# A change to a kernel

A Trainium2 kernel in Tile for eight cores. Each change is traced through the code before it is run; then its result is given, and at the end why.

## The reference

~~~python
import math
import jax, jax.numpy as jnp
from jax import lax
import numpy as np
D_MODEL = 1024
BATCH = 1
SEQ = 512
DEPTH = 1
LRU_HEADS = 8
LRU_BLOCK = D_MODEL // 8
D_LRU = LRU_HEADS * LRU_BLOCK
CONV_GROUPS = 4
D_CONV = CONV_GROUPS * (D_MODEL // 8)
D_MIX = D_LRU + D_CONV
D_IN = 2 * D_LRU + 3 * D_CONV
IN_SPLITS = (D_LRU, 2 * D_LRU, 2 * D_LRU + D_CONV, 2 * D_LRU + 2 * D_CONV)
LRU_CONV_W = 4
LRU_PADS = ((LRU_CONV_W - 1, 0), (0, LRU_CONV_W - 1))
LRU_C = 8.0
SHORT_CONV_W = 3
PEER_HEADS = 8
PEER_QDIM = 256
PEER_HALF = PEER_QDIM // 2
N_KEYS = 128
N_EXPERTS = N_KEYS * N_KEYS
PEER_TOPK = 16
PEER_CHUNK = 128
LN_EPS = 1e-5
RMS_EPS = 1e-6
ALPHA = (2.0 * DEPTH) ** 0.25
BETA = (8.0 * DEPTH) ** -0.25
kernel_name = "hymba_griffin_shortconv_peer_encoder_block"
def layer_norm(x, g, b):
    xf = x.astype(jnp.float32)
    mu = jnp.mean(xf, axis=-1, keepdims=True)
    var = jnp.mean(jnp.square(xf - mu), axis=-1, keepdims=True)
    y = (xf - mu) * lax.rsqrt(var + LN_EPS) * g.astype(jnp.float32) + b.astype(jnp.float32)
    return y.astype(x.dtype)
def rms_norm(x, g):
    xf = x.astype(jnp.float32)
    y = xf * lax.rsqrt(jnp.mean(jnp.square(xf), axis=-1, keepdims=True) + RMS_EPS) * g.astype(jnp.float32)
    return y.astype(x.dtype)
def depthwise_conv(x, w, pad):
    c = x.shape[-1]
    return lax.conv_general_dilated(
        x, w[:, None, :].astype(x.dtype), window_strides=(1,), padding=[pad],
        dimension_numbers=("NWC", "WIO", "NWC"), feature_group_count=c)
def block_diag_linear(x, w, b):
    bsz, s, d = x.shape
    xh = x.reshape(bsz, s, LRU_HEADS, LRU_BLOCK)
    y = jnp.einsum("bshi,hij->bshj", xh, w.astype(x.dtype)).reshape(bsz, s, d)
    return y + b.astype(x.dtype)
def _linear_recurrence_combine(left, right):
    a_l, b_l = left
    a_r, b_r = right
    return a_l * a_r, a_r * b_l + b_r
def rg_lru(xc, w_a, b_a, w_x, b_x, lam, reverse):
    r = jax.nn.sigmoid(block_diag_linear(xc, w_a, b_a).astype(jnp.float32))
    i = jax.nn.sigmoid(block_diag_linear(xc, w_x, b_x).astype(jnp.float32))
    log_a = -LRU_C * r * jax.nn.softplus(-lam.astype(jnp.float32))
    a = jnp.exp(log_a)
    u = jnp.sqrt(-jnp.expm1(2.0 * log_a)) * (i * xc.astype(jnp.float32))
    if reverse:
        a = jnp.flip(a, axis=1)
        u = jnp.flip(u, axis=1)
    _, h = lax.associative_scan(_linear_recurrence_combine, (a, u), axis=1)
    if reverse:
        h = jnp.flip(h, axis=1)
    return h.astype(xc.dtype)
def peer(x, w_q, k1, k2, u_tab, v_tab):
    bsz, s, d = x.shape
    t = bsz * s
    xt = x.reshape(t, d)
    q = (xt @ w_q.astype(x.dtype)).reshape(t, PEER_HEADS, 2, PEER_HALF)
    s1 = jnp.einsum("thd,kd->thk", q[:, :, 0], k1.astype(x.dtype)).astype(jnp.float32)
    s2 = jnp.einsum("thd,kd->thk", q[:, :, 1], k2.astype(x.dtype)).astype(jnp.float32)
    v1, i1 = lax.top_k(s1, PEER_TOPK)
    v2, i2 = lax.top_k(s2, PEER_TOPK)
    cand_s = (v1[..., :, None] + v2[..., None, :]).reshape(t, PEER_HEADS, PEER_TOPK * PEER_TOPK)
    cand_i = (i1[..., :, None] * N_KEYS + i2[..., None, :]).reshape(t, PEER_HEADS, PEER_TOPK * PEER_TOPK)
    top_s, pos = lax.top_k(cand_s, PEER_TOPK)
    idx = jnp.take_along_axis(cand_i, pos, axis=-1)
    g = jax.nn.softmax(top_s, axis=-1)
    n_blocks = t // PEER_CHUNK
    e_per_tok = PEER_HEADS * PEER_TOPK
    xb_all = xt.reshape(n_blocks, PEER_CHUNK, d)
    ib_all = idx.reshape(n_blocks, PEER_CHUNK, e_per_tok)
    gb_all = g.reshape(n_blocks, PEER_CHUNK, e_per_tok).astype(x.dtype)
    def expert_block(args):
        xb, ib, gb = args
        u = u_tab[ib].astype(x.dtype)
        act = jax.nn.gelu(jnp.einsum("cd,ced->ce", xb, u), approximate=False)
        v = v_tab[ib].astype(x.dtype)
        return jnp.einsum("ce,ced->cd", gb * act, v)
    y = lax.map(expert_block, (xb_all, ib_all, gb_all))
    return y.reshape(bsz, s, d)
def setup_float32(seed: int = 0) -> dict:
    key = jax.random.key(0)
    ks = jax.random.split(key, 28)
    f32 = jnp.float32
    L = DEPTH
    def nrm(k, shape, scale):
        return jax.random.normal(k, shape, f32) * scale
    a0 = jax.random.uniform(ks[10], (L, 2, D_LRU), f32, minval=0.9, maxval=0.999)
    p = a0 ** (1.0 / LRU_C)
    lam = jnp.log(p) - jnp.log1p(-p)
    return {
        "x": nrm(ks[0], (BATCH, SEQ, D_MODEL), 1.0),
        "ln_emb_g": 1.0 + nrm(ks[1], (D_MODEL,), 0.02),
        "ln_emb_b": nrm(ks[2], (D_MODEL,), 0.02),
        "w_in": nrm(ks[3], (L, D_MODEL, D_IN), D_MODEL ** -0.5),
        "lru_conv_w": nrm(ks[4], (L, 2, LRU_CONV_W, D_LRU), LRU_CONV_W ** -0.5),
        "lru_conv_b": nrm(ks[5], (L, 2, D_LRU), 0.01),
        "lru_wa": nrm(ks[6], (L, 2, LRU_HEADS, LRU_BLOCK, LRU_BLOCK), LRU_BLOCK ** -0.5),
        "lru_ba": nrm(ks[7], (L, 2, D_LRU), 0.01),
        "lru_wx": nrm(ks[8], (L, 2, LRU_HEADS, LRU_BLOCK, LRU_BLOCK), LRU_BLOCK ** -0.5),
        "lru_bx": nrm(ks[9], (L, 2, D_LRU), 0.01),
        "lru_lambda": lam,
        "conv_w": nrm(ks[11], (L, SHORT_CONV_W, D_CONV), SHORT_CONV_W ** -0.5),
        "norm_lru_g": 1.0 + nrm(ks[12], (L, D_LRU), 0.02),
        "norm_conv_g": 1.0 + nrm(ks[13], (L, D_CONV), 0.02),
        "w_out": nrm(ks[14], (L, D_MIX, D_MODEL), BETA * D_MIX ** -0.5),
        "ln1_g": 1.0 + nrm(ks[15], (L, D_MODEL), 0.02),
        "ln1_b": nrm(ks[16], (L, D_MODEL), 0.02),
        "peer_wq": nrm(ks[17], (L, D_MODEL, PEER_HEADS * PEER_QDIM), D_MODEL ** -0.5),
        "peer_k1": nrm(ks[18], (L, N_KEYS, PEER_HALF), PEER_HALF ** -0.5),
        "peer_k2": nrm(ks[19], (L, N_KEYS, PEER_HALF), PEER_HALF ** -0.5),
        "peer_u": nrm(ks[20], (L, N_EXPERTS, D_MODEL), D_MODEL ** -0.5),
        "peer_v": nrm(ks[21], (L, N_EXPERTS, D_MODEL), BETA),
        "ln2_g": 1.0 + nrm(ks[22], (L, D_MODEL), 0.02),
        "ln2_b": nrm(ks[23], (L, D_MODEL), 0.02),
    }
def reference_float32(x, ln_emb_g, ln_emb_b, w_in, lru_conv_w, lru_conv_b, lru_wa, lru_ba, lru_wx, lru_bx,
              lru_lambda, conv_w, norm_lru_g, norm_conv_g, w_out, ln1_g, ln1_b,
              peer_wq, peer_k1, peer_k2, peer_u, peer_v, ln2_g, ln2_b):
    h = layer_norm(x, ln_emb_g, ln_emb_b)
    for l in range(DEPTH):
        z = h @ w_in[l].astype(h.dtype)
        xr, gate, cb, cc, cx = jnp.split(z, IN_SPLITS, axis=-1)
        lru = None
        for d, pad in enumerate(LRU_PADS):
            xc = depthwise_conv(xr, lru_conv_w[l, d], pad) + lru_conv_b[l, d].astype(xr.dtype)
            hd = rg_lru(xc, lru_wa[l, d], lru_ba[l, d], lru_wx[l, d], lru_bx[l, d],
                        lru_lambda[l, d], reverse=(d == 1))
            lru = hd if lru is None else lru + hd
        y_lru = jax.nn.gelu(gate) * lru
        y_conv = cb * depthwise_conv(cc * cx, conv_w[l], (1, 1))
        mix = jnp.concatenate([rms_norm(y_lru, norm_lru_g[l]),
                               rms_norm(y_conv, norm_conv_g[l])], axis=-1)
        h = layer_norm(ALPHA * h + mix @ w_out[l].astype(h.dtype), ln1_g[l], ln1_b[l])
        f = peer(h, peer_wq[l], peer_k1[l], peer_k2[l], peer_u[l], peer_v[l])
        h = layer_norm(ALPHA * h + f, ln2_g[l], ln2_b[l])
    return h
_drawn_inputs = setup_float32
def setup_float32(seed=0):
    import zlib
    import numpy as np
    out = dict(_drawn_inputs(seed))
    spreads = {}
    factors = {'lru_ba': 20.279, 'lru_bx': 6.741, 'norm_conv_g': 2.694, 'ln2_g': 7.967, 'ln2_b': 8.217}
    for name, (base, spread) in spreads.items():
        noise = np.random.default_rng([zlib.crc32(name.encode()), seed]).standard_normal(out[name].shape)
        drawn = base * np.exp(spread * noise) if base else spread * noise
        out[name] = __import__('jax').numpy.asarray(drawn.astype(out[name].dtype))
    for name, factor in factors.items():
        out[name] = (out[name] * factor).astype(out[name].dtype)
    return out
def setup_inputs():
    return {k: jnp.asarray(v).astype(jnp.bfloat16) for k, v in setup_float32(0).items()}
def reference(**inputs):
    out = reference_float32(**{k: v.astype(jnp.float32) for k, v in inputs.items()})
    return jax.tree.map(lambda v: v.astype(jnp.bfloat16), out)
~~~

## The kernel

This version passes the check below. Parts that the changes do not touch are left out, as marked.

~~~python
from contextlib import ExitStack
import concourse.bass as bass
import concourse.tile as tile
from concourse import mybir
from concourse.masks import make_identity
AF = mybir.ActivationFunctionType
ALU = mybir.AluOpType
AX = mybir.AxisListType
F32 = mybir.dt.float32
BF = mybir.dt.bfloat16
I32 = mybir.dt.int32
U32 = mybir.dt.uint32
# ... lines 13 to 16 left out
def input_shard_spec():
    return {
# ... lines 19 to 28 left out
        "peer_u": (None, C8, None),
        "peer_v": (None, C8, None),
    }
def kernel(tc, ins, outs):
    nc = tc.nc
    out = outs[0]
    V, A, P, T = nc.vector, nc.scalar, nc.gpsimd, nc.tensor
    pid = nc.sync.partition_id()
    D = nc.sync.dma_start
    es = ExitStack()
    es.enter_context(tc.manual_schedule())
    P0 = es.enter_context(tc.sbuf_pool(name="p0", bufs=1))
# ... lines 41 to 43 left out
    def sm(name):
        return PS.tile([128, 512], F32, name=name, tag="sm", bufs=2)
    def tp(name, n=1024):
        return PS.tile([128, n], BF, name=name, tag="tp", bufs=2)
    identf = P0.tile([128, 128], F32, name="identf")
    identb = P0.tile([128, 128], BF, name="identb")
    onesf = P0.tile([128, 128], F32, name="onesf")
    onesb = P0.tile([128, 1], BF, name="onesb")
    mhalf = P0.tile([128, 8], F32, name="mhalf")
    sel64 = P0.tile([128, 64], BF, name="sel64")
    f64 = P0.tile([128, 64], F32, name="f64")
    f32_ = P0.tile([128, 32], F32, name="f32")
    f16 = P0.tile([128, 16], F32, name="f16")
    pair2 = P0.tile([128, 2, 64], F32, name="pair2")
    pair4 = P0.tile([128, 4, 32], F32, name="pair4")
    sel32 = P0.tile([128, 32], BF, name="sel32")
    iotaI = P0.tile([128, 128], I32, name="iotaI")
    iota16 = P0.tile([128, 16], BF, name="iota16")
    hmask = P0.tile([128, 2], BF, name="hmask")
    yr = P0.tile([128, 8, 64], BF, name="yr")
    ycr = P0.tile([64, 8, 64], BF, name="ycr")
    str_ = P0.tile([128, 8, 2], F32, name="str")
    H1T = P0.tile([128, 8, 8, 64], BF, name="H1T")
    UT = P0.tile([128, 16, 8, 128], BF, name="UT")
    h1 = P0.tile([128, 512], F32, name="h1")
    hT = P0.tile([128, 2, 8, 64], BF, name="hT")
    h1c = P0.tile([128, 4, 256], F32, name="h1c")
    g2 = P0.tile([128, 256], BF, name="g2")
    b2 = P0.tile([128, 256], BF, name="b2")
    kk = P0.tile([128, 2, 128], BF, name="kk")
    kT = P0.tile([128, 2, 128], BF, name="kT")
    rq = es.enter_context(tc.sbuf_pool(name="wqp", bufs=1, side="right"))
    wq = rq.tile([128, 8, 2048], BF, name="wq")
    wqf = wq[:].rearrange("p a c -> p (a c)")
    rs = ExitStack()
    W = rs.enter_context(tc.sbuf_pool(name="wp", bufs=1, side="right"))
    g1 = W.tile([128, 512], BF, name="g1")
    b1 = W.tile([128, 512], BF, name="b1")
    wol = W.tile([128, 8, 1024], BF, name="wol")
    woc = W.tile([64, 8, 1024], BF, name="woc")
    hres = W.tile([128, 512], F32, name="hres")
    e1 = ExitStack()
    E = e1.enter_context(tc.sbuf_pool(name="early", bufs=1))
    make_identity(nc, identf[:])
# ... lines 88 to 104 stand in the diff
    D(out=VR[14:16, :], in_=ins["lru_lambda"][0])
    D(out=VR[16:17, :], in_=ins["norm_lru_g"][:, :])
    D(out=VR[17:20, 0:64], in_=ins["conv_w"][0])
    D(out=VR[20:21, 0:64], in_=ins["norm_conv_g"][:, :])
    wa = E.tile([128, 2, 128], BF, name="wa")
# ... lines 110 to 165 stand in the diff
        ps = tp("xps")
        for dt in range(8):
            T.transpose(ps[:, dt * 128:(dt + 1) * 128], xt[:, i, dt * 128:(dt + 1) * 128], identb[:])
        A.copy(xT[:, :, i * 128:(i + 1) * 128], ps[:].rearrange("p (a b) -> p a b", a=8))
        st = E.tile([128, 2, 6], F32, name="st", bufs=2)
        for s in range(2):
            V.bn_stats(st[:, s, :], xt[:, i, s * 512:(s + 1) * 512])
# ... lines 173 to 196 stand in the diff
            T.matmul(ps[0:n, :], wg[:, dt, c0:c0 + n], xT[:, dt, :], start=dt == 0, stop=False)
        return ps
    def zend(ps, c0, n):
# ... lines 200 to 214 stand in the diff
    T.transpose(vps2[:, 0:21], VR[:], identb[0:21, 0:21])
    VC = E.tile([128, 21], F32, name="VC")
    V.tensor_copy(VC[:], vps2[:, 0:21])
    def col(i, n=128):
        return VC[0:n, i:i + 1]
    hb = E.tile([128, 4], F32, name="hb")
    V.tensor_scalar(hb[:], VC[:, 10:14], 0.5, None, ALU.mult)
    dw = E.tile([128, 8, 128], BF, name="dw")
    for k in range(8):
        V.tensor_scalar(dw[:, k, :], identb[:], col(k), None, ALU.mult)
    spl = E.tile([128, 2], F32, name="spl")
    A.activation(spl[:], VC[:, 14:16], AF.Softplus, scale=-1.0)
    c4 = E.tile([128, 2], F32, name="c4")
    xrp = E.tile([128, 518], BF, name="xrp")
    P.memset(xrp[:, 0:3], 0.0)
# ... lines 230 to 237 stand in the diff
        for k in range(4):
            o = k + 3 * d
            T.matmul(ps[:], dw[:, d * 4 + k, :], xrp[:, o:o + 512], start=k == 0, stop=k == 3)
        if d == 0:
# ... lines 242 to 248 stand in the diff
    uu = th[:, 2:4, :]
    hh = a2
    pri = []
    for d in range(2):
        ps = mm("ri")
        T.matmul(ps[:], wa[:, d, :], xc[:, d, :], start=True, stop=True)
        A.activation(th[:, d, :], ps[:], AF.Tanh, scale=0.5, bias=hb[:, d:d + 1])
        A.activation(aa[:, d, :], th[:, d, :], AF.Exp, scale=c4[:, d:d + 1], bias=c4[:, d:d + 1])
        ps = mm("ri")
        T.matmul(ps[:], wx[:, d, :], xc[:, d, :], start=True, stop=True)
        pri.append(ps)
    for d in range(2):
        A.activation(th[:, 2 + d, :], pri[d][:], AF.Tanh, scale=0.5, bias=hb[:, 2 + d:3 + d])
    for d in range(2):
        V.scalar_tensor_tensor(a2[:, d, :], aa[:, d, :], -0.25, aa[:, d, :], ALU.mult, ALU.mult)
# ... lines 264 to 297 stand in the diff
    ys = E.tile([128, 8, 64], BF, name="ys")
    ysq = E.tile([128, 512], BF, name="ysq")
    V.tensor_tensor(yl[:], hh[:, 0, :], hh[:, 1, :], ALU.add)
    V.scalar_tensor_tensor(ys[:].rearrange("p a b -> p (a b)"), yl[:], col(16), gl[:], ALU.mult, ALU.mult)
    col1 = tc.collective(replica_groups=GROUPS, shared_outs=[yr[:], ycr[:], str_[:], H1T[:]], sems=4)
    cc = col1.__enter__()
    sy, sc_, sst, sh = cc.sems
# ... lines 305 to 319 stand in the diff
    inc_s = cc.remote_dma_broadcast_einops(str_[:], sts[:], remote_sem=sst, rearrange="R p S f -> S p R f")
# ... lines 321 to 351 stand in the diff
    V.tensor_scalar(hres[:], hres[:], ALPHA, None, ALU.mult)
    kps = tp("kps")
    for i in range(2):
        T.transpose(kps[:, i * 128:(i + 1) * 128], kk[:, i, :], identb[:])
    A.copy(kT[:], kps[:, 0:256].rearrange("p (a b) -> p a b", a=2))
    e1.close()
    L = es.enter_context(tc.sbuf_pool(name="late", bufs=1, reuse_waits="tile"))
    ACTT = L.tile([128, 16, 512], BF, name="ACTT")
# ... lines 360 to 367 stand in the diff
        for n in range(2):
            T.matmul(pc[n * 64:(n + 1) * 64, :], ycr[:, r, :], woc[:, r, n * 512:(n + 1) * 512], start=r == 0, stop=r == 7)
    for r in range(8):
        for n in range(2):
            T.matmul(pl[n * 64:(n + 1) * 64, :], yr[:, r, :], wol[:, r, n * 512:(n + 1) * 512], start=r == 0, stop=r == 7)
    st2 = W.tile([128, 2], F32, name="st2")
    V.tensor_reduce(st2[:], str_[:].rearrange("p r k -> p k r"), AX.X, ALU.add)
# ... lines 375 to 399 stand in the diff
    col1.__exit__(None, None, None)
    P.iota(iota[:], [[1, 128], [0, 16]], base=0, channel_multiplier=0, allow_small_or_imprecise_dtypes=True)
    for q in range(4):
        for ch in range(4):
            o = (q // 2) * 64 + ch * 16
            D(out=h1c[q * 32:q * 32 + 16, ch, :], in_=h1[o:o + 16, (q % 2) * 256:(q % 2) * 256 + 256])
# ... lines 406 to 413 stand in the diff
    FIN = M.tile([128, 4, 8, 256], BF, name="FIN")
    qhi = M.tile([128, 1024], BF, name="qhi")
    qlo = M.tile([128, 1024], BF, name="qlo")
    S = M.tile([128, 8, 128], F32, name="S")
    vv = M.tile([128, 8, 16], F32, name="vv")
    ii = M.tile([128, 8, 16], I32, name="ii")
    i_f = M.tile([128, 8, 16], BF, name="i_f")
    cd = M.tile([128, 4, 112], F32, name="cd")
    tv = M.tile([128, 4, 16], F32, name="tv")
    def q_part(qp, b):
        h4, hf = b // 2, b % 2
        for hg in range(2):
            o = ((b % 4) * 2 + hg) * 64
            c = (hg * 4 + h4) * 256 + hf * 128
            for dt in range(8):
                for w in range(2):
                    T.matmul(qp[:, o:o + 64], wq[:, dt, c:c + 128], hT[:, w, dt, :],
                             start=dt == 0 and w == 0, stop=dt == 7 and w == 1)
    def q_split(qp, n):
        s = slice(n * 512, (n + 1) * 512)
        A.copy(qhi[:, s], qp[:])
        V.tensor_tensor(qlo[:, s], qp[:], qhi[:, s], ALU.subtract)
    def scores(n):
        ps = mm("sc")
        for b in range(4):
            o = (n * 4 + b) * 128
            T.matmul(ps[:, b * 128:(b + 1) * 128], qhi[:, o:o + 128], kT[:, b % 2, :], start=True, stop=False)
            T.matmul(ps[:, b * 128:(b + 1) * 128], qlo[:, o:o + 128], kT[:, b % 2, :], start=False, stop=True)
# ... lines 442 to 452 stand in the diff
                        v1[:, :, 0:4].unsqueeze(3).to_broadcast([128, 2, 4, 16]),
                        v2.unsqueeze(2).to_broadcast([128, 2, 4, 16]), ALU.add)
        V.tensor_tensor(cd[:, hs, 64:112].rearrange("p h (a b) -> p h a b", a=12),
                        v1[:, :, 4:16].unsqueeze(3).to_broadcast([128, 2, 12, 4]),
                        v2[:, :, 0:4].unsqueeze(2).to_broadcast([128, 2, 12, 4]), ALU.add)
        V.scalar_tensor_tensor(cd[:, hs, :].bitcast(I32), cd[:, hs, :].bitcast(I32), -128,
                               iotaI[:, 0:112].unsqueeze(1).to_broadcast([128, 2, 112]),
                               ALU.bitwise_and, ALU.bitwise_or)
        for h in range(n * 2, n * 2 + 2):
            V.max(tv[:, h, 0:8], cd[:, h, :])
            V.match_replace(cd[:, h, :], tv[:, h, 0:8], cd[:, h, :], NEG)
            V.max(tv[:, h, 8:16], cd[:, h, :])
    qp = [mm("q0"), mm("q1")]
    for b in range(4):
        q_part(qp[0], b)
    q_split(qp[0], 0)
# ... lines 469 to 493 stand in the diff
    val = M.tile([128, 3, 64], BF, name="val")
    ex = M.tile([128, 4, 16], F32, name="ex")
    V.tensor_tensor(ex[:], tv[:], tv[:, :, 0:1].to_broadcast([128, 4, 16]), ALU.subtract)
    A.activation(ex[:], ex[:], AF.Exp)
    pos_ = M.tile([128, 64], I32, name="pos")
    pos = pos_[:]
    V.tensor_scalar(pos, tv[:].rearrange("p h k -> p (h k)").bitcast(I32), 127, None, ALU.bitwise_and)
    s4 = M.tile([128, 64], I32, name="s4")
    s2_ = M.tile([128, 64], I32, name="s2")
    am = M.tile([128, 64], BF, name="am")
    bm = M.tile([128, 64], I32, name="bm")
    bmf = M.tile([128, 64], BF, name="bmf")
    V.tensor_scalar(s4[:], pos, 4, None, ALU.arith_shift_right)
    V.tensor_scalar(s2_[:], pos, 2, None, ALU.arith_shift_right)
    V.scalar_tensor_tensor(am[:], s2_[:], -12.0, s4[:], ALU.add, ALU.max)
# ... lines 509 to 511 left out
    for w, (src, off) in enumerate(((am, 0), (bmf, 1))):
        eq = S[:].rearrange("p b k -> p (b k)").bitcast(BF)[:, w * 1024:w * 1024 + 1024].rearrange(
            "p (h k a) -> p h k a", h=4, k=16)
        V.tensor_tensor(eq, src[:].rearrange("p (h k) -> p h k", h=4).unsqueeze(3).to_broadcast([128, 4, 16, 16]),
                        iota16[:].unsqueeze(1).unsqueeze(1).to_broadcast([128, 4, 16, 16]), ALU.is_equal)
        V.tensor_tensor(eq, eq, i_f[:, off::2, :].unsqueeze(2).to_broadcast([128, 4, 16, 16]), ALU.mult)
        with nc.allow_low_precision(reason="sum with a single nonzero term, an integer below 128"):
            V.tensor_reduce(val[:, w, :].rearrange("p (h k) -> p h k", h=4), eq, AX.X, ALU.add)
    zz = M.tile([128, 4], F32, name="zz")
    V.tensor_reduce(zz[:], ex[:], AX.X, ALU.add)
    V.reciprocal(zz[:], zz[:])
    V.tensor_tensor(val[:, 2, :].rearrange("p (h k) -> p h k", h=4), ex[:],
                    zz[:].unsqueeze(2).to_broadcast([128, 4, 16]), ALU.mult)
# ... lines 525 to 530 stand in the diff
    ID = M.tile([128, 3, 64], BF, name="ID")
    V.tensor_copy(ID[:], ips[:, 0:192].rearrange("p (a b) -> p a b", a=3))
    def wqv_(o):
        return wqf[:, o * 2048:(o + 1) * 2048]
    onehot = {}
    def hot(ch):
        o1 = wqv_(ch % 2).rearrange("p (i t) -> p i t", t=16)
        o2 = wqv_(2 + ch % 2).rearrange("p (i t) -> p i t", t=16)
        ts = slice(ch * 16, (ch + 1) * 16)
        def bc(q):
            return ID[:, q, ts].unsqueeze(1).to_broadcast([128, 128, 16])
        V.tensor_tensor(o1, iota[:], bc(0), ALU.is_equal)
# ... lines 543 to 593 stand in the diff
                         start=j == 0, stop=j == 15)
    def vsend(ch, py):
        yo = M.tile([128, 1024], BF, name="yo", bufs=2)
        A.copy(yo[:, 0:512], py[0][:])
# ... lines 598 to 610 stand in the diff
        fin_inc[ch] = cc.remote_dma_broadcast_einops(FIN[:, ch, :, :], fo[:], remote_sem=sems[8 + ch],
                                                     repeat="R p f -> S p R f")
    ov = out[0].rearrange("(r c t) (q d) -> c q t r d", r=8, c=4, q=4)
    def store(ch):
# ... lines 615 to 637 stand in the diff
~~~

## The check

Each version is built for the chip and then run in the instruction-level simulator with its race detector on. The run must end, and the outputs must be finite and agree with the reference within bounds. A version can fail by a data race, a semaphore race, a deadlock, NaN or inf, wrong values, a read of memory that it has not written, or a refusal by the build. The simulator fills memory that was never written with NaN and refuses most reads of bytes that still belong to an earlier tile. Tile gives a tile its slot at its first write; tiles of one tag take their slots in the order in which the code first writes them, while other ready work may be reordered; a deadlock over slots is found when the kernel is built. The race detector takes semaphore waits and drains, with what follows from them, as order. Queue order serves between TensorE's matmuls and transposes, except in the row-tile case below; on another engine it does not order a compute instruction's write after an earlier compute instruction's read, whatever the distance. It also counts as data races, when nothing orders them, two engines on one PSUM bank and 32-partition quadrant, reads included; two matmuls from different row tiles of one tiling mode into one bank and quadrant; and two Pool instructions in which different Q7 cores both read or both write the same 16 partitions, the cores being counted from each operand's start partition. A wait on an engine's compute instruction covers its earlier compute instructions. Most reads of SBUF or PSUM bytes last written under another tensor's name are refused, padding included.

## Change 1, to the kernel above

~~~diff
--- before.py
+++ after.py
@@ -88,17 +88,22 @@
     V.tensor_copy(identb[:], identf[:])
     VG = E.tile([16, 128], BF, name="VG")
     VR = E.tile([21, 128], BF, name="VR")
-    V.memset(VR[:], 0.0)
     xt = E.tile([128, 4, 1024], BF, name="xt")
+    win = E.tile([128, 8, 448], BF, name="win")
+    wiv = ins["w_in"][0].rearrange("(a p) c -> p a c", p=128)
+    def x_load(i):
+        D(out=xt[:, i, :], in_=ins["x"][0, i * 128:(i + 1) * 128, :])
     D(out=VG[0:8, :], in_=ins["ln_emb_g"][:].rearrange("(r c) -> r c", r=8))
     D(out=VG[8:16, :], in_=ins["ln_emb_b"][:].rearrange("(r c) -> r c", r=8))
-    for i in range(4):
-        D(out=xt[:, i, :], in_=ins["x"][0, i * 128:(i + 1) * 128, :])
-    win = E.tile([128, 8, 448], BF, name="win")
-    wiv = ins["w_in"][0].rearrange("(a p) c -> p a c", p=128)
+    x_load(0)
+    x_load(1)
     D(out=win[:, :, 0:128], in_=wiv[:, :, bass.ds(pid * 128, 128)])
+    x_load(2)
+    x_load(3)
+    V.memset(VR[:], 0.0)
     D(out=VR[0:8, :], in_=ins["lru_conv_w"][0].rearrange("d k c -> (d k) c"))
-    D(out=win[:, :, 128:256], in_=wiv[:, :, bass.ds(pid * 128 + 1024, 128)])
+    for n, off in enumerate((2560, 3072)):
+        D(out=win[:, :, 256 + n * 64:320 + n * 64], in_=wiv[:, :, bass.ds(pid * 64 + off, 64)])
     D(out=VR[8:10, :], in_=ins["lru_conv_b"][0])
     D(out=VR[10:12, :], in_=ins["lru_ba"][0])
     D(out=VR[12:14, :], in_=ins["lru_bx"][0])
@@ -110,56 +115,88 @@
     wx = E.tile([128, 2, 128], BF, name="wx")
     D(out=wa[:], in_=ins["lru_wa"][0].rearrange("d h i j -> i (d h) j"))
     D(out=wx[:], in_=ins["lru_wx"][0].rearrange("d h i j -> i (d h) j"))
-    for n, off in enumerate((2560, 3072, 2048)):
-        D(out=win[:, :, 256 + n * 64:320 + n * 64], in_=wiv[:, :, bass.ds(pid * 64 + off, 64)])
+    D(out=win[:, :, 128:256], in_=wiv[:, :, bass.ds(pid * 128 + 1024, 128)])
+    D(out=win[:, :, 384:448], in_=wiv[:, :, bass.ds(pid * 64 + 2048, 64)])
     def bcast(t, ap, q):
         n = 1024 // q
         D(out=t[:], in_=ap.rearrange("(q c) -> q c", q=q).unsqueeze(1).to_broadcast([q, 128 // q, n]))
+    NW = 13
+    un = [wqf[:, j * 1024:(j + 1) * 1024] for j in range(NW)]
+    un += [P0.tile([128, 1024], BF, name=f"un{b}")[:] for b in range(16 - NW)]
+    def u_load(j):
+        D(out=un[j], in_=ins["peer_u"][0, j * 128:(j + 1) * 128, :])
+    def u_tile(j, eng):
+        ps = tp("ups")
+        for dt in range(8):
+            T.transpose(ps[:, dt * 128:(dt + 1) * 128], un[j][:, dt * 128:(dt + 1) * 128], identb[:])
+        src = ps[:].rearrange("p (a b) -> p a b", a=8)
+        if eng is A:
+            A.copy(UT[:, j, :, :], src)
+        else:
+            V.tensor_copy(UT[:, j, :, :], src)
     xo = E.tile([128, 512], BF, name="xo")
-    for n in range(2):
-        D(out=xo[n * 64:(n + 1) * 64, :], in_=ins["x"][0, bass.ds(pid * 64, 64), n * 512:(n + 1) * 512])
     g0 = E.tile([128, 512], BF, name="g0")
     b0 = E.tile([128, 512], BF, name="b0")
-    bcast(g0, ins["ln_emb_g"][:], 2)
-    bcast(b0, ins["ln_emb_b"][:], 2)
+    for j in range(6):
+        u_load(j)
     D(out=kk[:, 0, :], in_=ins["peer_k1"][0])
     D(out=kk[:, 1, :], in_=ins["peer_k2"][0])
     D(out=woc[:], in_=ins["w_out"][0, 1024:1536, :].rearrange("(r p) d -> p r d", p=64))
-    D(out=wol[:], in_=ins["w_out"][0, 0:1024, :].rearrange("(r p) d -> p r d", p=128))
+    for n in range(2):
+        D(out=xo[n * 64:(n + 1) * 64, :], in_=ins["x"][0, bass.ds(pid * 64, 64), n * 512:(n + 1) * 512])
+    bcast(g0, ins["ln_emb_g"][:], 2)
+    bcast(b0, ins["ln_emb_b"][:], 2)
+    for n in range(2):
+        D(out=wol[:, n * 4:(n + 1) * 4, :],
+          in_=ins["w_out"][0, n * 512:(n + 1) * 512, :].rearrange("(r p) d -> p r d", p=128))
     bcast(g1, ins["ln1_g"][0], 2)
     bcast(b1, ins["ln1_b"][0], 2)
-    NU = 3
-    un = [P0.tile([128, 1024], BF, name=f"un{b}") for b in range(NU)]
-    def u_load(j):
-        D(out=un[j % NU][:], in_=ins["peer_u"][0, j * 128:(j + 1) * 128, :])
-    def u_tile(j):
-        ps = tp("ups")
-        for dt in range(8):
-            T.transpose(ps[:, dt * 128:(dt + 1) * 128], un[j % NU][:, dt * 128:(dt + 1) * 128], identb[:])
-        A.copy(UT[:, j, :, :], ps[:].rearrange("p (a b) -> p a b", a=8))
-        if j + NU < 16:
-            u_load(j + NU)
-    for j in range(NU):
+    for j in range(6, 16):
         u_load(j)
     wqv = ins["peer_wq"][0].rearrange("(a p) c -> p a c", p=128)
-    for q in range(4):
-        for hg in range(2):
-            D(out=wq[:, :, hg * 1024 + q * 256:hg * 1024 + q * 256 + 256],
-              in_=wqv[:, :, hg * 1024 + q * 256:hg * 1024 + q * 256 + 256])
+    def q_cols(t, dt, n):
+        return t[:, dt, :].rearrange("p (g n c) -> p g n c", g=2, n=2)[:, :, n, :]
+    for n in range(2):
+        for dt in range(8):
+            D(out=q_cols(wq[:], dt, n), in_=q_cols(wqv, dt, n))
     V.memset(onesf[:], 1.0)
     V.memset(onesb[:], 1.0)
     V.memset(mhalf[:], -0.5)
     P.iota(iotaI[:], [[1, 128]], base=0, channel_multiplier=0)
     P.iota(iota16[:], [[1, 16]], base=0, channel_multiplier=0, allow_small_or_imprecise_dtypes=True)
     P.memset(h1c[:], 0.0)
+    warm = P0.tile([128, 2], F32, name="warm")
+    V.memset(warm[:], 1.0)
+    A.activation(warm[:, 0:1], warm[:, 1:2], AF.Sqrt)
+    V.tensor_tensor(f64[:], identf[:, 0:64], identf[:, 64:128], ALU.add)
+    V.tensor_tensor(f32_[:], f64[:, 0:32], f64[:, 32:64], ALU.add)
+    V.tensor_tensor(f16[:], f32_[:, 0:16], f32_[:, 16:32], ALU.add)
+    V.tensor_copy(sel64[:], f64[:])
+    V.memset(sel32[:], 0.0)
+    V.tensor_copy(sel32[:, 0:16], f16[:])
+    V.tensor_scalar(pair2[:], f64[:].unsqueeze(1).to_broadcast([128, 2, 64]), 0.5, None, ALU.mult)
+    V.tensor_scalar(pair4[:], f32_[:].unsqueeze(1).to_broadcast([128, 4, 32]), 0.25, None, ALU.mult)
+    V.memset(hmask[:], 0.0)
+    V.memset(hmask[0:64, 0:1], 1.0)
+    V.memset(hmask[64:128, 1:2], 1.0)
     vps = tp("vps")
     T.transpose(vps[:, 0:16], VG[:], identb[0:16, 0:16])
-    GB = E.tile([128, 8, 3], BF, name="GB")
+    GB = E.tile([128, 8, 5], BF, name="GB")
     gb16 = E.tile([128, 8], BF, name="gb16")
     V.memset(GB[:], 0.0)
-    V.tensor_scalar(GB[:, :, 1], vps[:, 0:8], -1.0, None, ALU.mult)
-    V.tensor_copy(GB[:, :, 2], vps[:, 8:16])
+    V.tensor_scalar(GB[:, :, 2], vps[:, 0:8], -1.0, None, ALU.mult)
+    V.tensor_scalar(GB[:, :, 3], vps[:, 0:8], -1.0, None, ALU.mult)
+    V.tensor_copy(GB[:, :, 4], vps[:, 8:16])
     V.tensor_copy(gb16[:], vps[:, 0:8])
+    ones2 = E.tile([5, 128], BF, name="ones2")
+    V.memset(ones2[:], 0.0)
+    V.memset(ones2[0:2, :], 1.0)
+    wg = E.tile([128, 8, 448], BF, name="wg")
+    def wscale(c0, n):
+        P.tensor_tensor(wg[:, :, c0:c0 + n], win[:, :, c0:c0 + n],
+                        gb16[:].unsqueeze(2).to_broadcast([128, 8, n]), ALU.mult)
+    wscale(0, 128)
+    wscale(256, 128)
     mv = E.tile([128, 4, 2], F32, name="mv")
     xT = E.tile([128, 8, 512], BF, name="xT")
     for i in range(4):
@@ -173,24 +210,24 @@
         V.bn_aggr(mv[:, i, :], st[:])
     ve = E.tile([128, 4], F32, name="ve")
     V.tensor_scalar(ve[:], mv[:, :, 1], 1e-5, None, ALU.add)
-    st3 = E.tile([128, 4, 3], F32, name="st3")
-    P.tensor_tensor(st3[:, :, 0], ve[:], mhalf[:, 0:4], ALU.pow)
-    wg = E.tile([128, 8, 448], BF, name="wg")
-    def wscale(c0, n):
-        V.tensor_tensor(wg[:, :, c0:c0 + n], win[:, :, c0:c0 + n],
-                        gb16[:].unsqueeze(2).to_broadcast([128, 8, n]), ALU.mult)
-    wscale(0, 128)
-    V.tensor_copy(st3[:, :, 1], mv[:, :, 0])
-    V.tensor_tensor(st3[:, :, 2], ve[:], st3[:, :, 0], ALU.mult)
-    CB = E.tile([3, 448], BF, name="CB")
-    rowsb = E.tile([3, 512], BF, name="rowsb")
-    rowsf = E.tile([1, 512], F32, name="rowsf")
+    std = E.tile([128, 4], F32, name="std")
+    A.activation(std[:], ve[:], AF.Sqrt)
+    st5 = E.tile([128, 4, 5], BF, name="st5")
+    V.tensor_copy(st5[:, :, 2], mv[:, :, 0])
+    V.tensor_tensor(st5[:, :, 3], mv[:, :, 0], st5[:, :, 2], ALU.subtract)
+    rstd = E.tile([128, 4], F32, name="rstd")
+    V.reciprocal(rstd[:], std[:])
+    V.tensor_copy(st5[:, :, 0], rstd[:])
+    V.tensor_tensor(st5[:, :, 1], rstd[:], st5[:, :, 0], ALU.subtract)
+    V.tensor_copy(st5[:, :, 4], std[:])
+    CB = E.tile([5, 448], BF, name="CB")
+    rowsb = E.tile([5, 512], BF, name="rowsb")
     Rb = E.tile([128, 512], F32, name="Rb")
     def cproj(c0, n):
         ps = sm("cps")
         for dt in range(8):
-            T.matmul(ps[0:3, 0:n], GB[:, dt, :], win[:, dt, c0:c0 + n], start=dt == 0, stop=dt == 7)
-        A.copy(CB[:, c0:c0 + n], ps[0:3, 0:n])
+            T.matmul(ps[0:5, 0:n], GB[:, dt, :], win[:, dt, c0:c0 + n], start=dt == 0, stop=dt == 7)
+        A.copy(CB[:, c0:c0 + n], ps[0:5, 0:n])
     def zbegin(c0, n, name):
         ps = mm(name)
         for dt in range(8):
@@ -200,15 +237,13 @@
         T.matmul(ps[0:n, :], CB[:, c0:c0 + n], rowsb[:], start=False, stop=True)
         return ps
     cproj(0, 128)
+    rps = tp("rps")
+    for i in range(4):
+        T.transpose(rps[0:5, i * 128:(i + 1) * 128], st5[:, i, :], identb[:])
+    V.tensor_copy(rowsb[:], rps[0:5, 0:512])
     zx = zbegin(0, 128, "zx")
-    rps = sm("rps")
-    for i in range(4):
-        T.transpose(rps[0:3, i * 128:(i + 1) * 128], st3[:, i, :], identf[:])
-    A.copy(rowsf[:], rps[0:1, :])
-    V.tensor_copy(rowsb[:], rps[0:3, :])
-    wscale(128, 128)
     Rps = mm("Rps")
-    T.matmul(Rps[:], onesf[0:1, :], rowsf[:], start=True, stop=True)
+    T.matmul(Rps[:], ones2[:], rowsb[:], start=True, stop=True)
     zend(zx, 0, 128)
     A.copy(Rb[:], Rps[:])
     vps2 = tp("vps2")
@@ -230,8 +265,17 @@
     P.memset(xrp[:, 515:518], 0.0)
     V.tensor_tensor(xrp[:, 3:515], zx[:], Rb[:], ALU.mult)
     V.tensor_scalar(c4[:], spl[:], -4.0, None, ALU.mult)
+    cproj(128, 320)
+    zcx = zend(zbegin(256, 128, "zcx"), 256, 128)
     R2 = E.tile([64, 512], F32, name="R2")
     P.tensor_tensor(R2[:], Rb[0:64, :], Rb[0:64, :], ALU.mult)
+    wscale(128, 128)
+    wscale(384, 64)
+    A.activation(warm[:, 0:1], warm[:, 1:2], AF.Exp)
+    scr = win[:].rearrange("p a b -> p (a b)").bitcast(F32)
+    zcc = scr[0:64, 0:512]
+    pp = scr[0:64, 512:1026]
+    cvt = scr[0:64, 1030:1542]
     xc = E.tile([128, 2, 512], BF, name="xc")
     for d in range(2):
         ps = mm("cv")
@@ -242,7 +286,12 @@
             A.activation(xc[:, d, :], ps[:], AF.Identity, bias=col(8 + d))
         else:
             V.tensor_scalar(xc[:, d, :], ps[:], col(8 + d), None, ALU.add)
-    wscale(256, 192)
+    P.memset(pp[:, 0:1], 0.0)
+    P.memset(pp[:, 513:514], 0.0)
+    V.tensor_tensor(zcc, zcx[0:64, :], R2[:], ALU.mult)
+    V.tensor_tensor(pp[:, 1:513], zcx[64:128, :], zcc, ALU.mult)
+    V.tensor_scalar(cvt, pp[:, 0:512], col(17, 64), None, ALU.mult)
+    V.scalar_tensor_tensor(cvt, pp[:, 1:513], col(18, 64), cvt, ALU.mult, ALU.add)
     th = xt[:].rearrange("p a b -> p (a b)").bitcast(F32).rearrange("p (k t) -> p k t", k=4)
     aa = E.tile([128, 2, 512], F32, name="aa")
     a2 = E.tile([128, 2, 512], F32, name="a2")
@@ -264,34 +313,22 @@
         V.tensor_scalar(a2[:, d, :], a2[:, d, :], 0.25, 1e-30, ALU.add, ALU.max)
     for d in range(2):
         A.activation(a2[:, d, :], a2[:, d, :], AF.Sqrt)
-    cproj(128, 320)
-    zcx = zend(zbegin(256, 128, "zcx"), 256, 128)
     zg_ = zend(zbegin(128, 128, "zg"), 128, 128)
     zcb = zend(zbegin(384, 64, "zcb"), 384, 64)
-    scr = win[:].rearrange("p a b -> p (a b)").bitcast(F32)
-    zcc = scr[0:64, 0:512]
-    pp = scr[0:64, 512:1026]
-    cvt = scr[0:64, 1030:1542]
+    V.scalar_tensor_tensor(cvt, pp[:, 2:514], col(19, 64), cvt, ALU.mult, ALU.add)
     V.scalar_tensor_tensor(uu[:, 0, :], th[:, 2, :], 1.0, xc[:, 0, :], ALU.add, ALU.mult)
     V.scalar_tensor_tensor(uu[:, 1, :], th[:, 3, :], 1.0, xc[:, 1, :], ALU.add, ALU.mult)
-    V.memset(pp[:, 0:1], 0.0)
-    V.memset(pp[:, 513:514], 0.0)
-    V.tensor_tensor(zcc, zcx[0:64, :], R2[:], ALU.mult)
-    V.tensor_tensor(pp[:, 1:513], zcx[64:128, :], zcc, ALU.mult)
     zg = E.tile([128, 512], F32, name="zg")
     V.tensor_tensor(zg[:], zg_[:], Rb[:], ALU.mult)
     gl = zg
     A.activation(gl[:], zg[:], AF.Gelu_apprx_tanh)
-    P.tensor_scalar(cvt, pp[:, 0:512], col(17, 64), None, ALU.mult)
-    cv2 = E.tile([64, 512], F32, name="cv2")
-    for k in (1, 2):
-        P.tensor_scalar(cv2[:], pp[:, k:k + 512], col(17 + k, 64), None, ALU.mult)
-        P.tensor_tensor(cvt, cvt, cv2[:], ALU.add)
+    u_tile(0, A)
+    u_tile(1, A)
+    u_tile(2, A)
     V.tensor_tensor(uu[:, 0, :], uu[:, 0, :], a2[:, 0, :], ALU.mult)
     V.tensor_tensor_scan(hh[:, 0, :], aa[:, 0, :], uu[:, 0, :], 0.0, ALU.mult, ALU.add)
     V.tensor_tensor(uu[:, 1, :], uu[:, 1, :], a2[:, 1, :], ALU.mult)
     V.tensor_tensor_scan(hh[:, 1, ::-1], aa[:, 1, ::-1], uu[:, 1, ::-1], 0.0, ALU.mult, ALU.add)
-    V.tensor_tensor(zcc, zcb[0:64, :], Rb[0:64, :], ALU.mult)
     ycs = E.tile([64, 8, 64], BF, name="ycs")
     ycq = E.tile([64, 512], BF, name="ycq")
     yl = E.tile([128, 512], F32, name="yl")
@@ -305,15 +342,19 @@
     inc_y = cc.remote_dma_broadcast_einops(yr[:], ys[:], remote_sem=sy, rearrange="R p S f -> S p R f")
     V.tensor_tensor(yl[:], yl[:], gl[:], ALU.mult)
     A.activation(ysq[:], yl[:], AF.Square)
+    V.tensor_tensor(zcc, zcb[0:64, :], Rb[0:64, :], ALU.mult)
     V.scalar_tensor_tensor(ycs[:].rearrange("p a b -> p (a b)"), cvt, col(20, 64), zcc, ALU.mult, ALU.mult)
     inc_c = cc.remote_dma_broadcast_einops(ycr[:], ycs[:], remote_sem=sc_, rearrange="R p S f -> S p R f")
     V.tensor_tensor(cvt, cvt, zcc, ALU.mult)
     A.activation(ycq[:], cvt, AF.Square)
     sps = sm("sps")
-    for j in range(8):
-        for n in range(2):
-            o = sps[n * 64:(n + 1) * 64, :]
+    for n in range(2):
+        o = sps[n * 64:(n + 1) * 64, :]
+        for j in range(8):
             T.matmul(o[:, 2 * j:2 * j + 1], ysq[:, j * 64:(j + 1) * 64], onesb[:], start=True, stop=True)
+    for n in range(2):
+        o = sps[n * 64:(n + 1) * 64, :]
+        for j in range(8):
             T.matmul(o[:, 2 * j + 1:2 * j + 2], ycq[:, j * 64:(j + 1) * 64], onesb[0:64, :], start=True, stop=True)
     sts = E.tile([128, 8, 2], F32, name="sts")
     V.tensor_copy(sts[:], sps[:, 0:16].rearrange("p (a b) -> p a b", a=8))
@@ -321,31 +362,27 @@
     cc.wait_inc(sy, inc_y, acquire=[yr[:]])
     cc.wait_inc(sc_, inc_c, acquire=[ycr[:]])
     cc.wait_inc(sst, inc_s, acquire=[str_[:]])
-    V.tensor_tensor(f64[:], identf[:, 0:64], identf[:, 64:128], ALU.add)
-    V.tensor_tensor(f32_[:], f64[:, 0:32], f64[:, 32:64], ALU.add)
-    V.tensor_tensor(f16[:], f32_[:, 0:16], f32_[:, 16:32], ALU.add)
-    V.tensor_copy(sel64[:], f64[:])
-    V.memset(sel32[:], 0.0)
-    V.tensor_copy(sel32[:, 0:16], f16[:])
-    V.tensor_scalar(pair2[:], f64[:].unsqueeze(1).to_broadcast([128, 2, 64]), 0.5, None, ALU.mult)
-    V.tensor_scalar(pair4[:], f32_[:].unsqueeze(1).to_broadcast([128, 4, 32]), 0.25, None, ALU.mult)
-    V.memset(hmask[:], 0.0)
-    V.memset(hmask[0:64, 0:1], 1.0)
-    V.memset(hmask[64:128, 1:2], 1.0)
-    def ln_stats(pool, src, pair, name):
+    def ln_moments(pool, src, name):
         st = pool.tile([128, 6], F32, name=name + "s")
         V.bn_stats(st[:], src)
         m = pool.tile([128, 2], F32, name=name + "m")
         V.bn_aggr(m[:], st[:])
         V.scalar_tensor_tensor(m[:, 1:2], m[:, 0:1], m[:, 0:1], m[:, 1:2], ALU.mult, ALU.add)
+        return m
+    def ln_finish(pool, m, pair, name):
         ps = sm(name + "p")
         T.matmul(ps[:, 0:2], pair[:].rearrange("p a b -> p (a b)"), m[:], start=True, stop=True)
         r = pool.tile([128, 4], F32, name=name + "r")
         V.tensor_copy(r[:, 0:2], ps[:, 0:2])
         V.scalar_tensor_tensor(r[:, 2:3], r[:, 0:1], r[:, 0:1], r[:, 1:2], ALU.mult, ALU.subtract)
         V.tensor_scalar(r[:, 2:3], r[:, 2:3], -1.0, 1e-5, ALU.mult, ALU.add)
-        P.tensor_tensor(r[:, 3:4], r[:, 2:3], mhalf[:, 0:1], ALU.pow)
+        A.activation(r[:, 2:3], r[:, 2:3], AF.Sqrt)
+        V.reciprocal(r[:, 3:4], r[:, 2:3])
         return r[:, 0:1], r[:, 3:4]
+    def ln_stats(pool, src, pair, name):
+        return ln_finish(pool, ln_moments(pool, src, name), pair, name)
+    u_tile(3, A)
+    u_tile(4, A)
     mu, rr = ln_stats(E, xo[:], pair2, "l0")
     V.scalar_tensor_tensor(hres[:], xo[:], mu, g0[:], ALU.subtract, ALU.mult)
     V.scalar_tensor_tensor(hres[:], hres[:], rr, b0[:], ALU.mult, ALU.add)
@@ -360,8 +397,8 @@
     Gr = L.tile([128, 4, 8, 256], BF, name="Gr")
     VV = L.tile([128, 16, 1024], BF, name="VV")
     iota = L.tile([128, 128, 16], BF, name="iota")
-    for j in range(3):
-        u_tile(j)
+    for j in range(5, 10):
+        u_tile(j, V if j % 3 == 2 else A)
     pl = mm("pl")
     pc = mm("pc")
     for r in range(8):
@@ -375,25 +412,29 @@
     V.tensor_scalar(st2[:, 0:1], st2[:, 0:1], 1.0 / 1024, 1e-6, ALU.mult, ALU.add)
     V.tensor_scalar(st2[:, 1:2], st2[:, 1:2], 1.0 / 512, 1e-6, ALU.mult, ALU.add)
     rms = W.tile([128, 2], F32, name="rms")
-    P.tensor_tensor(rms[:], st2[:], mhalf[:, 0:2], ALU.pow)
+    A.activation(st2[:], st2[:], AF.Sqrt)
+    V.reciprocal(rms[:], st2[:])
+    for j in range(10, 13):
+        u_tile(j, A)
     pre = W.tile([128, 512], F32, name="pre")
     V.scalar_tensor_tensor(pre[:], pc[:], rms[:, 1:2], hres[:], ALU.mult, ALU.add)
     V.scalar_tensor_tensor(pre[:], pl[:], rms[:, 0:1], pre[:], ALU.mult, ALU.add)
     mu, rr = ln_stats(W, pre[:], pair2, "l1")
-    for j in range(3, 6):
-        u_tile(j)
+    u_tile(13, A)
+    u_tile(14, A)
+    u_tile(15, A)
     V.scalar_tensor_tensor(h1[:], pre[:], mu, g1[:], ALU.subtract, ALU.mult)
-    V.scalar_tensor_tensor(h1[:], h1[:], rr, b1[:], ALU.mult, ALU.add)
     hi = W.tile([128, 512], BF, name="hi")
     lo = W.tile([128, 512], BF, name="lo")
-    A.copy(hi[:], h1[:])
+    V.scalar_tensor_tensor(hi[:], h1[:], rr, b1[:], ALU.mult, ALU.add)
+    V.scalar_tensor_tensor(h1[:], h1[:], rr, b1[:], ALU.mult, ALU.add)
     V.tensor_tensor(lo[:], h1[:], hi[:], ALU.subtract)
     for w, src in enumerate((hi, lo)):
         ps = tp("hps")
         for k in range(4):
             T.transpose(ps[:, k * 128:(k + 1) * 128], src[:, k * 128:(k + 1) * 128], identb[:])
-        V.tensor_copy(hT[:, w, :, :].rearrange("p (n k) t -> p k n t", n=2),
-                      ps[:, 0:512].rearrange("p (k n t) -> p k n t", k=4, n=2))
+        A.copy(hT[:, w, :, :].rearrange("p (n k) t -> p k n t", n=2),
+               ps[:, 0:512].rearrange("p (k n t) -> p k n t", k=4, n=2))
         if w == 0:
             inc = cc.remote_dma_broadcast_einops(H1T[:], hT[:, 0, :, :], remote_sem=sh, repeat="R p a b -> S p R a b")
     cc.wait_inc(sh, inc, acquire=[H1T[:]])
@@ -406,8 +447,8 @@
     bcast(g2, ins["ln2_g"][0], 4)
     bcast(b2, ins["ln2_b"][0], 4)
     def v_load(q):
-        D(out=VV[:, q * 4:(q + 1) * 4, :],
-          in_=ins["peer_v"][0, q * 512:(q + 1) * 512, :].rearrange("(a p) d -> p a d", p=128))
+        A.dma_start(out=VV[:, q * 2:(q + 1) * 2, :],
+                    in_=ins["peer_v"][0, q * 256:(q + 1) * 256, :].rearrange("(a p) d -> p a d", p=128))
     rs.close()
     M = es.enter_context(tc.sbuf_pool(name="mid", bufs=1, side="right", reuse_waits="tile"))
     Yr = M.tile([128, 4, 1024], BF, name="Yr")
@@ -442,11 +483,12 @@
         V.scalar_tensor_tensor(S[:, n * 4:(n + 1) * 4, :].bitcast(I32),
                                ps[:].rearrange("p (a b) -> p a b", a=4).bitcast(I32), -128,
                                iotaI[:].unsqueeze(1).to_broadcast([128, 4, 128]), ALU.bitwise_and, ALU.bitwise_or)
-    def topk(n):
+    def topk1(n):
         for b in range(n * 4, n * 4 + 4):
             V.max(vv[:, b, 0:8], S[:, b, :])
             V.match_replace(S[:, b, :], vv[:, b, 0:8], S[:, b, :], NEG)
             V.max(vv[:, b, 8:16], S[:, b, :])
+    def topk2(n):
         hs = slice(n * 2, n * 2 + 2)
         v1, v2 = vv[:, n * 4:n * 4 + 4:2, :], vv[:, n * 4 + 1:n * 4 + 4:2, :]
         V.tensor_tensor(cd[:, hs, 0:64].rearrange("p h (a b) -> p h a b", a=4),
@@ -469,25 +511,30 @@
     q_part(qp[1], 4)
     q_part(qp[1], 5)
     scores(0)
-    topk(0)
+    topk1(0)
     q_part(qp[1], 6)
     q_part(qp[1], 7)
     q_split(qp[1], 1)
     col2 = tc.collective(replica_groups=GROUPS, shared_outs=[Gr[:], Yr[:], FIN[:]], sems=12)
     cc = col2.__enter__()
     sems = cc.sems
-    def act(j):
-        if j < 10:
-            u_tile(j + 6)
+    def act(j, parts=()):
         ps = mm("ac")
         for dt in range(8):
             T.matmul(ps[:].rearrange("p (r t) -> p r t", r=8), UT[:, j, dt, :], H1T[:, :, dt, :],
                      start=dt == 0, stop=dt == 7)
+            if dt % 4 == 3 and len(parts) > dt // 4:
+                parts[dt // 4]()
         A.activation(ACTT[:, j, :], ps[:], AF.Gelu)
+    A.activation(warm[:, 0:1], warm[:, 1:2], AF.Gelu)
     act(0)
+    for q in range(8):
+        v_load(q)
     scores(1)
-    topk(1)
-    for j in range(1, 5):
+    topk2(0)
+    topk1(1)
+    topk2(1)
+    for j in range(1, 6):
         act(j)
     V.tensor_scalar(ii[:], vv[:].bitcast(I32), 127, None, ALU.bitwise_and)
     V.tensor_copy(i_f[:], ii[:])
@@ -525,6 +572,8 @@
     pad = M.tile([128, 3, 2, 64], BF, name="pad")
     V.tensor_tensor(pad[:], val[:].unsqueeze(2).to_broadcast([128, 3, 2, 64]),
                     hmask[:].unsqueeze(1).unsqueeze(3).to_broadcast([128, 3, 2, 64]), ALU.mult)
+    act(6)
+    act(7)
     ips = sm("ips")
     for q in range(3):
         T.matmul(ips[:, q * 64:(q + 1) * 64], pad[:, q, :, :].rearrange("p a b -> p (a b)"), sel64[:], start=True, stop=True)
@@ -543,51 +592,55 @@
         V.tensor_tensor(o2, iota[:], bc(1), ALU.is_equal)
         V.tensor_tensor(o1, o1, bc(2), ALU.mult)
         onehot[ch] = (o1, o2)
-    def gate(ch):
-        o1, o2 = onehot[ch]
-        gs = wqv_(4 + ch % 2).rearrange("p (c i t) -> p c i t", c=8, i=16)
-        for t4 in range(4):
+    def gate_part(ch, t4):
+        def run():
+            o1, o2 = onehot[ch]
+            gs = wqv_(4 + ch % 2).rearrange("p (c i t) -> p c i t", c=8, i=16)
             ps = sm("gp")
             for t in range(4):
                 tt = t4 * 4 + t
                 T.matmul(ps[:, t * 128:(t + 1) * 128], o2[:, :, tt], o1[:, :, tt], start=True, stop=True)
             A.copy(gs[:, :, :, t4 * 4:t4 * 4 + 4].rearrange("p c i t -> p t (c i)"),
                    ps[:].rearrange("p (t c) -> p t c", t=4))
-        return cc.remote_dma_broadcast_einops(Gr[:, ch, :, :], gs.rearrange("p c i t -> p c (i t)"),
-                                              remote_sem=sems[ch], rearrange="R p S f -> S p R f")
+        return run
+    def gsend(ch):
+        gs = wqv_(4 + ch % 2).rearrange("p (c f) -> p c f", c=8)
+        return cc.remote_dma_broadcast_einops(Gr[:, ch, :, :], gs, remote_sem=sems[ch], rearrange="R p S f -> S p R f")
     def gwait(ch, inc):
         cc.wait_inc(sems[ch], inc, acquire=[Gr[:, ch, :, :]])
-    for q in range(4):
-        v_load(q)
+    gas = {}
+    def gact(ch, half):
+        if half == 0:
+            gas[ch] = wqv_(6 + ch % 2).rearrange("p (j r t) -> p j r t", j=16, r=8)
+        js = slice(half * 8, half * 8 + 8)
+        V.tensor_tensor(gas[ch][:, js], Gr[:, ch, :, :].rearrange("p r (j t) -> p j r t", j=16)[:, js],
+                        ACTT[:].rearrange("p j (r t) -> p j r t", r=8)[:, js, :, ch * 16:(ch + 1) * 16], ALU.mult)
     hot(0)
-    for j in range(5, 8):
-        act(j)
     hot(1)
-    i0 = gate(0)
-    act(8)
-    act(9)
+    act(8, [gate_part(0, 0), gate_part(0, 1)])
+    act(9, [gate_part(0, 2), gate_part(0, 3)])
+    gi = [gsend(0)]
     hot(2)
-    i1 = gate(1)
-    gwait(0, i0)
-    act(10)
-    act(11)
+    act(10, [gate_part(1, 0), gate_part(1, 1)])
+    act(11, [gate_part(1, 2), gate_part(1, 3)])
+    gi.append(gsend(1))
+    gwait(0, gi[0])
     hot(3)
-    i2 = gate(2)
-    gwait(1, i1)
-    act(12)
-    act(13)
-    i3 = gate(3)
-    gwait(2, i2)
-    act(14)
-    act(15)
-    gwait(3, i3)
+    gact(0, 0)
+    act(12, [gate_part(2, 0), gate_part(2, 1)])
+    act(13, [gate_part(2, 2), gate_part(2, 3)])
+    gi.append(gsend(2))
+    gwait(1, gi[1])
+    act(14, [gate_part(3, 0), gate_part(3, 1)])
+    act(15, [gate_part(3, 2), gate_part(3, 3)])
+    gi.append(gsend(3))
+    gwait(2, gi[2])
+    A.activation(warm[:, 0:1], warm[:, 1:2], AF.Sqrt)
+    gact(0, 1)
+    gwait(3, gi[3])
     fin_inc = {}
-    def gact(ch):
-        ga = wqv_(6 + ch % 2).rearrange("p (j r t) -> p j r t", j=16, r=8)
-        V.tensor_tensor(ga, Gr[:, ch, :, :].rearrange("p r (j t) -> p j r t", j=16),
-                        ACTT[:].rearrange("p j (r t) -> p j r t", r=8)[:, :, :, ch * 16:(ch + 1) * 16], ALU.mult)
-        return ga
-    def vpart(ga, py, j0, j1):
+    def vpart(ch, py, j0, j1):
+        ga = gas[ch]
         for j in range(j0, j1):
             for n in range(2):
                 T.matmul(py[n][:], ga[:, j, :, :].rearrange("p r t -> p (r t)"), VV[:, j, n * 512:(n + 1) * 512],
@@ -598,13 +651,17 @@
         V.tensor_copy(yo[:, 512:1024], py[1][:])
         return cc.remote_dma_broadcast_einops(Yr[:, ch, :], yo[:], remote_sem=sems[4 + ch],
                                               rearrange="R (S p) f -> S (R p) f")
-    def ln2(ch):
+    x2t = {}
+    def ln2a(ch):
         pf = sm("pf")
         for q in range(4):
             T.matmul(pf[q * 32:(q + 1) * 32, 0:256], sel32[:], Yr[:, ch, q * 256:(q + 1) * 256], start=True, stop=True)
         x2 = M.tile([128, 256], F32, name="x2", bufs=2)
         V.scalar_tensor_tensor(x2[:], h1c[:, ch, :], ALPHA, pf[:, 0:256], ALU.mult, ALU.add)
-        mu, rr = ln_stats(M, x2[:], pair4, f"l2{ch}")
+        x2t[ch] = (x2, ln_moments(M, x2[:], f"l2{ch}"))
+    def ln2b(ch):
+        x2, m = x2t[ch]
+        mu, rr = ln_finish(M, m, pair4, f"l2{ch}")
         V.scalar_tensor_tensor(x2[:], x2[:], mu, g2[:], ALU.subtract, ALU.mult)
         fo = M.tile([128, 256], BF, name="fo", bufs=2)
         V.scalar_tensor_tensor(fo[:], x2[:], rr, b2[:], ALU.mult, ALU.add)
@@ -615,23 +672,25 @@
         cc.wait_inc(sems[8 + ch], fin_inc[ch], acquire=[FIN[:, ch, :, :]])
         for q in range(4):
             D(out=ov[ch, q], in_=FIN[q * 32:q * 32 + 16, ch, :, :])
-    ga = gact(0)
     for ch in range(4):
         py = [mm("y0"), mm("y1")]
-        vpart(ga, py, 0, 8)
+        vpart(ch, py, 0, 5)
         if ch > 0:
             cc.wait_inc(sems[3 + ch], yinc, acquire=[Yr[:, ch - 1, :]])
-            ln2(ch - 1)
+            ln2a(ch - 1)
+        vpart(ch, py, 5, 10)
+        if ch > 0:
+            ln2b(ch - 1)
         if ch < 3:
-            gan = gact(ch + 1)
-        vpart(ga, py, 8, 16)
+            gact(ch + 1, 0)
+            gact(ch + 1, 1)
+        vpart(ch, py, 10, 16)
         yinc = vsend(ch, py)
         if ch > 0:
             store(ch - 1)
-        if ch < 3:
-            ga = gan
     cc.wait_inc(sems[7], yinc, acquire=[Yr[:, 3, :]])
-    ln2(3)
+    ln2a(3)
+    ln2b(3)
     store(3)
     col2.__exit__(None, None, None)
     es.close()
~~~

### Trace

1. Hunks in order.
 - Loads: `VR` memset moves below the `x` loads. `win` slices are reordered.
 - `un` becomes 13 views of `wqf` plus three P0 tiles. All sixteen `u_load` and then the `wq` loads (by `n`, `dt`) are issued at the start, and `u_tile` no longer reloads.
 - Setup: `warm`, the `f64`…`hmask` constants move up, `GB` is five wide, `ones2` is new, `wscale` goes to Pool.
 - Statistics: `st5` is BF with five columns, `rowsb`/`CB` have five rows, `rps` moves to tag `tp`.
 - Convolution branch: `cproj(128,320)`, `zcx`, `scr`, `pp`, `cvt` move earlier, and `cv2` goes.
 - `sps` loop order changes, `ln_stats` splits, and Pool `pow` becomes Sqrt plus reciprocal.
 - `u_tile` calls are redistributed: 0–2, 3–4, 5–9, 10–12, 13–15.
 - `v_load` goes to `A` in eight pieces. `topk` splits, gates interleave into `act`, `gact` halves, `ln2a`/`ln2b` split.

2. Statistics rows. `GB` columns are 0, 0, -g, -g, b. `st5` columns are rstd high, rstd low, mean high, mean low, std. The closing matmul adds -(mean high + mean low)·gW + std·bW, and the later `Rb` factor gives rstd·(xgW - mean·gW) + bW. `ones2[0:2]` is 1 and its other rows 0, so `Rps` is rstd high + low. All five rows of `rowsb` and of `CB` are written before `zend`. Transposing `st5[:, i, :]` with `identb` keeps BF in and BF out. The algebra agrees with the reference.

3. Aliasing of `win`. `scr` views `win` as 1792 fp32 per partition: `zcc` 0–511, `pp` 512–1025, `cvt` 1030–1541. Does a write land before the last read of `win`? The last readers are `cproj(128, 320)`, `wscale(128, 128)` and `wscale(384, 64)`, all printed before `P.memset(pp[:, 0:1], 0.0)`. The access history then orders the writes behind them. `pp[:, 0:514]` is fully covered by two memsets and `pp[:, 1:513]`. `wg` columns 0–127 and 256–383 are scaled before `zx`/`zcx`, the others before `zg_`/`zcb`. Every Pool operand starts at partition 0, so cores keep their own partitions. Pool reads only SBUF there. Nothing breaks here.

4. `un` views. `un = [wqf[:, j * 1024:(j + 1) * 1024] for j in range(NW)]` with `NW = 13`, and `wqf` is `wq[:].rearrange("p a c -> p (a c)")`, 16384 columns. So `un[0]` is `wq[:, 0, 0:1024]`, `un[1]` is `wq[:, 0, 1024:2048]`, `un[6]` is `wq[:, 3, 0:1024]`, and `un[12]` is `wq[:, 6, 0:1024]`. `un[13]`–`un[15]` are separate tiles. When are these bytes next written?

5. The writer after the loads is `D(out=q_cols(wq[:], dt, n), in_=q_cols(wqv, dt, n))`, for `n` 0–1 and `dt` 0–7.
 - `q_cols` splits 2048 columns into g=2, n=2, c=512. With n=0 it covers 0–511 and 1024–1535; with n=1 it covers 512–1023 and 1536–2047.
 - First trip (n=0, dt=0): halves of `un[0]` and `un[1]` are overwritten.
 - Middle trip (n=1, dt=3): the second halves of `un[6]` and `un[7]`.
 - Trips with dt=6 overwrite `un[12]`; dt=7 touches no `un`.
 - After the sixteen trips every byte of `un[0]`–`un[12]` holds `peer_wq`.

6. Is any transpose of those tiles written before those DMAs? `u_load(j)` for 6–15 stands immediately above `wqv`, and the `wq` loop immediately follows. The first reader, `u_tile(0, A)`, stands much later, after `A.activation(gl[:], zg[:], AF.Gelu_apprx_tanh)`. Calls 1–12 come later still. The deferred definition of `u_tile` does not help: `D` is the DMA issue itself, traced where it stands. Dependencies follow code order, so `u_tile(j)` reads after the `wq` DMA, the last writer. Views of one tile share one tensor name, so the name rule refuses nothing, and the bytes are initialised. The overwrite is a write after a write on tracked bytes; Tile's dependency record covers it, and in any case the later DMA is the recorded last writer.

7. Consequence. `UT[:, j, :, :]` for j 0–12 receives transposed `peer_wq` chunks. `act(j)` multiplies them with `H1T`, so 13 of 16 expert blocks get activations unrelated to `peer_u`. `w_q` and `u` share the scale 1024^-0.5, so values stay finite and look ordinary. The gates still choose experts correctly, as `wq` itself ends up properly loaded, but the weights on `peer_v` (scale BETA, about 0.59) are wrong. The error feeds `ALPHA*h + f` and then the layer norm with `ln2_g` scaled by about 8. That is no rounding-sized change.

8. PSUM and PE order. In `sps` each column is a single `start=True, stop=True` product, so the loop swap leaves no open sum to disturb. Within `act`, gate products go to tag `sm` while the accumulator holds its own tile under the mm helper; they do not share a bank. The lines defining the mm pool are left out; `zcx`, `cv` and `ri` tiles are each consumed by printed readers ahead of the later reuse, so no slot cycle appears.

9. Sqrt replacements. `st2` and `r[:, 2:3]` have an epsilon added before Sqrt, and pad rows of `h1c` are zeroed by `P.memset(h1c[:], 0.0)`. No NaN source is seen. The Trainium skill recommends reciprocal on VectorE together with a Sqrt ACTIVATE, the same pair in the other order.

10. Tail. `gact(0, 0)` needs `ACTT` 0–7, written by `act(7)` at the latest; `gact(0, 1)` follows `act(15)`. `gate_part(2, ·)` rewrites the `gs` of chunk 0 after `gwait(0, ...)`, and chunk 3 after `gwait(1, ...)`. `v_load` issues from `A`, a hardware DMA queue on the Trainium skill's DMA page. `q * 2` for q 0–7 covers all 16 `VV` blocks before the first `vpart`. These close.

11. Weighing. One fault is certain on every schedule: `un[0]`–`un[12]` lose `peer_u` to `peer_wq` before their first transpose. No refusal, hang or race is established ahead of it. The run should finish with finite outputs far from the reference.

Verdict before the run: it gives wrong values (chance of passing: 4 in 100).

### Result

The version gave wrong values.

~~~text
AssertionError: relative error 2.661797e-01 > 2e-2
assert 0.2661797066913677 < 0.02
~~~

## Trying a fix

Steps 4 to 7 found this fault: the relative error 2.661797e-01 against 2e-2 fits `UT` blocks 0 to 12 built from `peer_wq`. Each `wq` row `dt` must be loaded after the transposes of `un[2 * dt]` and `un[2 * dt + 1]`; row 7 holds no `un` view.

~~~diff
--- before.py
+++ after.py
@@ -157,7 +157,9 @@
     def q_cols(t, dt, n):
         return t[:, dt, :].rearrange("p (g n c) -> p g n c", g=2, n=2)[:, :, n, :]
-    for n in range(2):
-        for dt in range(8):
-            D(out=q_cols(wq[:], dt, n), in_=q_cols(wqv, dt, n))
+    def wq_load(dts):
+        for n in range(2):
+            for dt in dts:
+                D(out=q_cols(wq[:], dt, n), in_=q_cols(wqv, dt, n))
+    wq_load(range(7, 8))
     V.memset(onesf[:], 1.0)
     V.memset(onesb[:], 1.0)
@@ -400,4 +402,5 @@
     for j in range(5, 10):
         u_tile(j, V if j % 3 == 2 else A)
+    wq_load(range(0, 5))
     pl = mm("pl")
     pc = mm("pc")
@@ -417,4 +420,5 @@
     for j in range(10, 13):
         u_tile(j, A)
+    wq_load(range(5, 7))
     pre = W.tile([128, 512], F32, name="pre")
     V.scalar_tensor_tensor(pre[:], pc[:], rms[:, 1:2], hres[:], ALU.mult, ALU.add)
~~~

Rows 0 to 4 are loaded after `u_tile(9)`, rows 5 and 6 after `u_tile(12)`, row 7 at the start: sixteen DMAs, each column once, all before the first `q_part`. Tile makes each later write wait for the transposes that read its bytes. No tile is added. The waits on the sync queue depend on nothing issued behind them, so a deadlock looks unlikely. What remains is a second numerical fault or a race that the wrong values hid. Chance of passing: 88 in 100.

The patched version passed the check.

The run confirms the cure: the loads now follow the last transposes of the `un` views they overwrite; it was not run on a chip. Given up is the early issue of fourteen of the sixteen `wq` DMAs, and the order of all `n=0` halves before any `n=1` half. Row 0 could be loaded right after `u_tile(1, A)`, the last reader of `un[0]` and `un[1]`. The rule given above the patch is too strict for row 6: `un[13]` is a tile of its own, so row 6 has to wait only for the transposes of `un[12]`, and the patch rightly loads it before `u_tile(13, A)`. The run tested the three placements together, none alone.

## Why change 1 failed

The rule is from the code and Tile's tracking of dependencies by program order: among the accesses to one tile, here `wq` with its `un` views, a read takes the last write that stands before it, and a write waits, of the reads, only for those that stand before it. Before the change `un` had tiles of its own in P0, and `u_load(j + NU)` stood inside `u_tile` after the transposes. A chip would compute the same wrong values, since the order of writes and reads is in the program itself (not run).

The trace in hindsight. The verdict of wrong values was right. Steps 4 to 6 decided it, and the patched version, which moves just those DMAs, confirms the cause. One sentence of step 10 is true of the order of the code but false as a guard on `gs`: it says "`gate_part(2, ·)` rewrites the `gs` of chunk 0 after `gwait(0, ...)`, and chunk 3 after `gwait(1, ...)`"; the wait acquires `Gr[:, ch, :, :]`, the receive buffer, and executes nothing, so it does not protect the source `gs`. What orders the rewrite is that the send is a push that reads `gs` on this core, and that `gsend` of the earlier chunk stands before the rewrite in the code, so Tile makes the write wait for that read. Step 8 rests on the left-out lines of the mm helper.

To carry over. When staging tiles become views of another buffer, list every later write to that buffer in code order and check that the last read of each staged byte stands before that write in the code.
